# Reordering of the setup stage (constant loads, memory K/V projection, constant transposes) and of the weight prefetches on the sync queue

A Trainium2 kernel in raw Bass, reviewed for correctness before it was run.

## The reference

~~~python
import jax, jax.numpy as jnp
from jax import lax
import numpy as np
D_MODEL = 1024
BATCH = 1
SEQ = 2048
DEPTH = 1
DEC_BATCH = 8
DEC_SEQ = 16
PAST_LEN = 128
CHUNK = 64
D_CONV = 512
CONV_WIDTH = 31
D_SG = 512
SG_HEADS = 4
SG_HEAD_DIM = D_SG // SG_HEADS
SG_CHUNK = 128
D_MIX = D_CONV + D_SG
N_MEM = 256
X_HEADS = 4
X_HEAD_DIM = D_MODEL // X_HEADS
N_GROUPS = 4
EXPERTS_PER_GROUP = 8
N_EXPERTS = N_GROUPS * EXPERTS_PER_GROUP
TOP_K = 2
D_EXPERT = 512
MOE_BLOCK = 128
EPS = 1e-6
kernel_name = "hybrid_conv_sgmlp_memxattn_hmoe_stream_step"
def rms_norm(x, g):
    xf = x.astype(jnp.float32)
    y = xf * lax.rsqrt(jnp.mean(xf * xf, axis=-1, keepdims=True) + EPS)
    return (y * g.astype(jnp.float32)).astype(x.dtype)
def layer_norm(x, g, b):
    xf = x.astype(jnp.float32)
    mu = jnp.mean(xf, axis=-1, keepdims=True)
    var = jnp.mean(jnp.square(xf - mu), axis=-1, keepdims=True)
    y = (xf - mu) * lax.rsqrt(var + EPS) * g.astype(jnp.float32) + b.astype(jnp.float32)
    return y.astype(x.dtype)
def conformer_conv(a_in, a_gate, hist, conv_w, conv_b, ln_g, ln_b):
    a = a_in * jax.nn.sigmoid(a_gate)
    ext = jnp.concatenate([hist.astype(a.dtype), a], axis=1)
    y = lax.conv_general_dilated(
        ext, conv_w[:, None, :].astype(ext.dtype), window_strides=(1,), padding='VALID',
        dimension_numbers=('NWC', 'WIO', 'NWC'), feature_group_count=D_CONV)
    y = jax.nn.silu(layer_norm(y + conv_b.astype(y.dtype), ln_g, ln_b))
    return y, ext[:, -(CONV_WIDTH - 1):]
def spatial_gate(u, v, w_s, b_s):
    B, T, _ = v.shape
    L = min(T, SG_CHUNK)
    mask = jnp.tril(jnp.ones((L, L), dtype=bool))
    w = jnp.where(mask, w_s[:, :L, :L], 0).astype(v.dtype)
    vc = v.reshape(B, T // L, L, SG_HEADS, SG_HEAD_DIM)
    s = jnp.einsum('hij,bcjhd->bcihd', w, vc) + b_s[:, :L].T[:, :, None].astype(v.dtype)
    return u * s.reshape(B, T, D_SG)
def memory_kv(mem, g_mem, w_mk, w_mv):
    B = mem.shape[0]
    m = rms_norm(mem, g_mem)
    k = (m @ w_mk).reshape(B, N_MEM, X_HEADS, X_HEAD_DIM)
    v = (m @ w_mv).reshape(B, N_MEM, X_HEADS, X_HEAD_DIM)
    return k, v
def memory_attend(h, mem_k, mem_v, w_xq, w_xo):
    B, T, _ = h.shape
    q = (h @ w_xq).reshape(B, T, X_HEADS, X_HEAD_DIM)
    s = jnp.einsum('bqhd,bkhd->bhqk', q, mem_k.astype(q.dtype)).astype(jnp.float32) * (X_HEAD_DIM ** -0.5)
    p = jax.nn.softmax(s, axis=-1).astype(q.dtype)
    o = jnp.einsum('bhqk,bkhd->bqhd', p, mem_v.astype(q.dtype)).reshape(B, T, D_MODEL)
    return o @ w_xo
def routed_experts(t, expert, w_eg, w_eu, w_ed):
    n, D = t.shape
    a = n * TOP_K
    flat = expert.reshape(-1)
    order = jnp.argsort(flat)
    sorted_e = flat[order]
    counts = jnp.bincount(flat, length=N_EXPERTS)
    padded = (counts + MOE_BLOCK - 1) // MOE_BLOCK * MOE_BLOCK
    pad_end = jnp.cumsum(padded)
    pad_start = pad_end - padded
    start = jnp.cumsum(counts) - counts
    slot = pad_start[sorted_e] + jnp.arange(a, dtype=jnp.int32) - start[sorted_e]
    n_blocks = -(-a // MOE_BLOCK) + N_EXPERTS
    token_of_slot = jnp.full((n_blocks * MOE_BLOCK,), n, jnp.int32).at[slot].set((order // TOP_K).astype(jnp.int32))
    block_expert = jnp.minimum(
        jnp.searchsorted(pad_end, jnp.arange(n_blocks, dtype=jnp.int32) * MOE_BLOCK, side='right'), N_EXPERTS - 1)
    xs = jnp.concatenate([t, jnp.zeros((1, D), t.dtype)], axis=0)[token_of_slot].reshape(n_blocks, MOE_BLOCK, D)
    def expert_block(args):
        xb, e = args
        return (jax.nn.silu(xb @ w_eg[e]) * (xb @ w_eu[e])) @ w_ed[e]
    ys = lax.map(expert_block, (xs, block_expert)).reshape(-1, D)
    slot_of_assign = jnp.zeros((a,), jnp.int32).at[order].set(slot)
    return ys[slot_of_assign].reshape(n, TOP_K, D)
def hier_moe(h, w_rg, b_rg, w_re, b_re, w_eg, w_eu, w_ed):
    B, T, D = h.shape
    t = h.reshape(-1, D)
    lg = (t @ w_rg).astype(jnp.float32) + b_rg.astype(jnp.float32)
    p_g = jax.nn.softmax(lg, axis=-1)
    g_idx = jnp.argmax(lg, axis=-1)
    g_w = jnp.take_along_axis(p_g, g_idx[:, None], axis=1)
    le = jnp.einsum('nd,gde->nge', t, w_re).astype(jnp.float32) + b_re.astype(jnp.float32)
    le = jnp.take_along_axis(le, g_idx[:, None, None], axis=1)[:, 0]
    top_v, top_i = lax.top_k(le, TOP_K)
    gate = g_w * jax.nn.softmax(top_v, axis=-1)
    expert = (g_idx[:, None] * EXPERTS_PER_GROUP + top_i).astype(jnp.int32)
    y = routed_experts(t, expert, w_eg, w_eu, w_ed)
    return jnp.einsum('nk,nkd->nd', gate.astype(t.dtype), y).reshape(B, T, D)
def trunk_layer(x, conv_hist, mem_k, mem_v, g_mix, w_in, conv_w, conv_b, ln_conv_g, ln_conv_b, ln_v_g, ln_v_b,
                w_sg, b_sg, w_out, g_xattn, w_xq, w_xo, g_ffn, w_rg, b_rg, w_re, b_re, w_eg, w_eu, w_ed):
    h = rms_norm(x, g_mix)
    z = h @ w_in
    a_in, a_gate, u, v = jnp.split(z, [D_CONV, 2 * D_CONV, 2 * D_CONV + D_SG], axis=-1)
    a_out, new_hist = conformer_conv(a_in, a_gate, conv_hist, conv_w, conv_b, ln_conv_g, ln_conv_b)
    v = layer_norm(v, ln_v_g, ln_v_b)
    b_out = spatial_gate(u, v, w_sg, b_sg)
    x = x + jnp.concatenate([a_out, b_out], axis=-1) @ w_out
    x = x + memory_attend(rms_norm(x, g_xattn), mem_k, mem_v, w_xq, w_xo)
    x = x + hier_moe(rms_norm(x, g_ffn), w_rg, b_rg, w_re, b_re, w_eg, w_eu, w_ed)
    return x, new_hist, v
def setup_inputs(seed: int = 0) -> dict:
    key = jax.random.key(seed)
    ks = iter(jax.random.split(key, 40))
    def nrm(shape, scale):
        return jax.random.normal(next(ks), shape, jnp.float32) * scale
    def gain(shape):
        return 1.0 + nrm(shape, 0.02)
    return {
        "x_prompt": nrm((BATCH, SEQ, D_MODEL), 1.0),
        "x_sample": nrm((DEC_BATCH, DEC_SEQ, D_MODEL), 1.0),
        "mem_prompt": nrm((BATCH, N_MEM, D_MODEL), 1.0),
        "state_conv": nrm((DEPTH, DEC_BATCH, CONV_WIDTH - 1, D_CONV), 0.5),
        "cache_mem_k": nrm((DEPTH, DEC_BATCH, N_MEM, X_HEADS, X_HEAD_DIM), 1.0),
        "cache_mem_v": nrm((DEPTH, DEC_BATCH, N_MEM, X_HEADS, X_HEAD_DIM), 1.0),
        "g_mix": gain((DEPTH, D_MODEL)),
        "w_in": nrm((DEPTH, D_MODEL, 2 * D_CONV + 2 * D_SG), D_MODEL ** -0.5),
        "conv_w": nrm((DEPTH, CONV_WIDTH, D_CONV), CONV_WIDTH ** -0.5),
        "conv_b": nrm((DEPTH, D_CONV), 0.02),
        "ln_conv_g": gain((DEPTH, D_CONV)),
        "ln_conv_b": nrm((DEPTH, D_CONV), 0.02),
        "ln_v_g": gain((DEPTH, D_SG)),
        "ln_v_b": nrm((DEPTH, D_SG), 0.02),
        "w_sg": nrm((DEPTH, SG_HEADS, SG_CHUNK, SG_CHUNK), SG_CHUNK ** -0.5),
        "b_sg": 1.0 + nrm((DEPTH, SG_HEADS, SG_CHUNK), 0.1),
        "w_out": nrm((DEPTH, D_MIX, D_MODEL), D_MIX ** -0.5),
        "g_mem": gain((DEPTH, D_MODEL)),
        "w_mk": nrm((DEPTH, D_MODEL, D_MODEL), D_MODEL ** -0.5),
        "w_mv": nrm((DEPTH, D_MODEL, D_MODEL), D_MODEL ** -0.5),
        "g_xattn": gain((DEPTH, D_MODEL)),
        "w_xq": nrm((DEPTH, D_MODEL, D_MODEL), D_MODEL ** -0.5),
        "w_xo": nrm((DEPTH, D_MODEL, D_MODEL), D_MODEL ** -0.5),
        "g_ffn": gain((DEPTH, D_MODEL)),
        "w_router_group": nrm((DEPTH, D_MODEL, N_GROUPS), D_MODEL ** -0.5),
        "b_router_group": nrm((DEPTH, N_GROUPS), 0.01),
        "w_router_expert": nrm((DEPTH, N_GROUPS, D_MODEL, EXPERTS_PER_GROUP), D_MODEL ** -0.5),
        "b_router_expert": nrm((DEPTH, N_GROUPS, EXPERTS_PER_GROUP), 0.01),
        "w_expert_gate": nrm((DEPTH, N_EXPERTS, D_MODEL, D_EXPERT), D_MODEL ** -0.5),
        "w_expert_up": nrm((DEPTH, N_EXPERTS, D_MODEL, D_EXPERT), D_MODEL ** -0.5),
        "w_expert_down": nrm((DEPTH, N_EXPERTS, D_EXPERT, D_MODEL), D_EXPERT ** -0.5),
        "g_final": gain((D_MODEL,)),
    }
def reference(x_prompt, x_sample, mem_prompt, state_conv, cache_mem_k, cache_mem_v, g_mix, w_in, conv_w, conv_b,
              ln_conv_g, ln_conv_b, ln_v_g, ln_v_b, w_sg, b_sg, w_out, g_mem, w_mk, w_mv, g_xattn, w_xq, w_xo,
              g_ffn, w_router_group, b_router_group, w_router_expert, b_router_expert, w_expert_gate,
              w_expert_up, w_expert_down, g_final):
    xp = x_prompt
    xs = x_sample
    conv_p, conv_s, mk_p, mv_p, sgv_s = [], [], [], [], []
    for i in range(DEPTH):
        lw = (g_mix[i], w_in[i], conv_w[i], conv_b[i], ln_conv_g[i], ln_conv_b[i], ln_v_g[i], ln_v_b[i],
              w_sg[i], b_sg[i], w_out[i], g_xattn[i], w_xq[i], w_xo[i], g_ffn[i], w_router_group[i],
              b_router_group[i], w_router_expert[i], b_router_expert[i], w_expert_gate[i], w_expert_up[i],
              w_expert_down[i])
        k_p, v_p = memory_kv(mem_prompt, g_mem[i], w_mk[i], w_mv[i])
        hist0 = jnp.zeros((xp.shape[0], CONV_WIDTH - 1, D_CONV), xp.dtype)
        xp, hist_p, _ = trunk_layer(xp, hist0, k_p, v_p, *lw)
        xs, hist_s, v_s = trunk_layer(xs, state_conv[i], cache_mem_k[i], cache_mem_v[i], *lw)
        conv_p.append(hist_p)
        conv_s.append(hist_s)
        mk_p.append(k_p)
        mv_p.append(v_p)
        sgv_s.append(v_s)
    y_prompt = rms_norm(xp, g_final)
    y_sample = rms_norm(xs, g_final)
    new_state_conv_prompt = jnp.stack(conv_p)
    new_state_conv_sample = jnp.stack(conv_s)
    new_cache_mem_k_prompt = jnp.stack(mk_p)
    new_cache_mem_v_prompt = jnp.stack(mv_p)
    new_state_sg_v_sample = jnp.stack(sgv_s)
    return (y_prompt, y_sample, new_state_conv_prompt, new_state_conv_sample, new_cache_mem_k_prompt,
            new_cache_mem_v_prompt, new_state_sg_v_sample)
_drawn_inputs = setup_inputs
def setup_inputs(seed=0):
    import zlib
    import numpy as np
    out = dict(_drawn_inputs(seed))
    spreads = {}
    factors = {'conv_b': 2.861,
     'ln_conv_g': 3.999,
     'ln_conv_b': 2.869,
     'ln_v_g': 2.89,
     'ln_v_b': 2.861,
     'g_mem': 2.876,
     'g_xattn': 8.0,
     'g_ffn': 2.717,
     'b_router_group': 5.112,
     'b_router_expert': 5.61,
     'g_final': 2.9}
    for name, (base, spread) in spreads.items():
        noise = np.random.default_rng([zlib.crc32(name.encode()), seed]).standard_normal(out[name].shape)
        drawn = base * np.exp(spread * noise) if base else spread * noise
        out[name] = __import__('jax').numpy.asarray(drawn.astype(out[name].dtype))
    for name, factor in factors.items():
        out[name] = (out[name] * factor).astype(out[name].dtype)
    return out
~~~

## The kernel before

This version passed the check below.

Parts that the change does not touch are left out, as marked.

~~~python
from contextlib import ExitStack, contextmanager
import numpy as np
import concourse.bass as bass
from concourse import mybir
F32 = mybir.dt.float32
I32 = mybir.dt.int32
U32 = mybir.dt.uint32
ALU = mybir.AluOpType
ACT = mybir.ActivationFunctionType
X = mybir.AxisListType.X
P = 128
D = 1024
KD = D // P
NT = 17
PT = 16
SEQS, SLEN = 8, 16
DC = 512
CG = DC // P
TAPS = 31
HIST = TAPS - 1
HEADS, HD = 4, 256
NMEM = 256
SCALE = HD ** -0.5
NG, EPG, NE = 4, 8, 32
DE = 512
KE = DE // P
TOK = NT * P
PAIRS = 2 * TOK
CAP = TOK
NBMAX = (PAIRS - NE) // P + NE
EXPERT_COLS = 3 * 4096
SLOTS = 3
EPS = 1e-6
LOW = -3.0e38
class Tile:
# ... lines 36 to 40 left out
    def exists(self, n=NT):
        return not isinstance(self.v, int) or 0 <= self.v < n
def fixed(v):
    return Tile(v, v // 2, v % 2)
def need(eng, sem, value):
    if isinstance(value, int) and value <= 0:
        return
    eng.wait_ge(sem, value)
# ... lines 49 to 57 left out
def build(nc, I, O):
# ... lines 59 to 69 left out
    with top:
        def alloc(stack):
            def sb(name, shape, dt=F32):
                return stack.enter_context(nc.sbuf_tensor(name, shape, dt))
            def pb(name, shape, dt=F32):
                return stack.enter_context(nc.psum_tensor(name, shape, dt))
            def sem(name):
                handle = stack.enter_context(nc.semaphore(name))
# ... lines 78 to 82 left out
        mixa_d = nc.dram_tensor("mixa_scratch", [NT, P, DC], F32, kind="Internal").ap()
        mixb_d = nc.dram_tensor("mixb_scratch", [NT, P, DC], F32, kind="Internal").ap()
        x1_d = nc.dram_tensor("x1_scratch", [NT, P, D], F32, kind="Internal").ap()
        oT_d = nc.dram_tensor("oT_scratch", [NT, P, D], F32, kind="Internal").ap()
        x2_d = nc.dram_tensor("x2_scratch", [NT, P, D], F32, kind="Internal").ap()
        h3_d = nc.dram_tensor("h3_scratch", [TOK + P // 2, D], F32, kind="Internal").ap()
        y_d = nc.dram_tensor("y_scratch", [PAIRS + P, D], F32, kind="Internal").ap()
        table_d = nc.dram_tensor("table_scratch", [NE * CAP, 1], I32, kind="Internal").ap()
        ident = sb("ident", [P, P])
        ones = sb("ones", [P, P])
        lower = sb("lower", [P, P])
        mhalf = sb("mhalf", [P, 1])
        gcol = sb("gcol", [P, 3 * KD])
        pcol = sb("pcol", [P, CG, 34])
        gates = sb("gates", [P, NT, 2])
        total = sb("total", [P, NE])
        W = sb("W", [P, SLOTS * EXPERT_COLS])
        w_in = W[:, 0:16384].rearrange("p (k n) -> p k n", k=KD)
        w_out = W[:, 16384:24576].rearrange("p (k n) -> p k n", k=KD)
        w_xq = W[:, 24576:32768].rearrange("p (k n) -> p k n", k=KD)
        w_xo = W[:, 0:8192].rearrange("p (k n) -> p k n", k=KD)
        w_mk = W[:, 16384:24576].rearrange("p (k n) -> p k n", k=KD)
# ... lines 105 to 109 left out
        win_here = sem("win_here")
        wout_here = sem("wout_here")
        wxq_here = sem("wxq_here")
        wxo_here = sem("wxo_here")
        kv_stack = ExitStack()
        sbk, _, _ = alloc(kv_stack)
        KT = sbk("KT", [P, 8, NMEM])
        V = sbk("V", [P, 2, D])
# ... lines 118 to 122 left out
        bsg_s = sbm("bsg_s", [P, HEADS])
        sext = sbm("sext", [P, CG, SEQS, HIST + SLEN])
        x_p = I["x_prompt"].rearrange("b (t p) d -> (b t) p d", p=P)
        x_s = I["x_sample"].rearrange("b t d -> (b t) d")
        kview = "(k p) n -> p k n"
        def load_x(sp, dst, t):
            if isinstance(t.v, int) and t.v == PT:
                return sp.dma_start(dst, x_s)
            return sp.dma_start(dst, x_p[bass.ds(t.v, 1), :, :].rearrange("a p d -> (a p) d"))
        def row(dram, t):
            return dram[bass.ds(t.v, 1), :, :].rearrange("a p d -> (a p) d")
        with one_stage() as st:
# ... lines 135 to 139 left out
            K = mem
            ss = sb("m_ss", [P, 2])
            rstd = sb("m_rstd", [P, 2])
            prow = memT[0:34, 0:2, :].rearrange("p a b -> p (a b)")
            sgw = sb("sgw", [P, HEADS, P])
            sgw_s = sb("sgw_s", [P, HEADS, P])
            tmp = [sb(f"m_tmp{i}", [P, DC]) for i in range(1)]
            grow = sb("grow", [3 * KD, P])
            prow = sb("prow", [34, DC])
            hrow = sb("hrow", [120, 2, DC])
            pst = [pb(f"m_pst{i}", [P, 8, P]) for i in range(1)]
            psc = [pb(f"m_psc{i}", [P, 4, P]) for i in range(2)]
            psk = [pb(f"m_psk{i}", [P, 512]) for i in range(4)]
            mem_here = sem("mem_here")
            small_here = sem("small_here")
            sg_here = sem("sg_here")
            blocks_here = sem("blocks_here")
            wmk_here = sem("wmk_here")
            wmv_here = sem("wmv_here")
            ident_set = sem("ident_set")
            ident_done = sem("ident_done")
            sgs_zero = sem("sgs_zero")
            sg_masked = sem("sg_masked")
            squares = sem("m_squares")
            eps_added = sem("m_eps")
            rstd_done = sem("m_rstd_done")
            normed = sem("m_normed")
            turned = sem("m_turned")
            memT_done = sem("memT_done")
            kv_psum = sem("kv_psum")
            kv_sbuf = sem("kv_sbuf")
            kt_psum = sem("kt_psum")
            kt_done = sem("kt_done")
            kv_out = sem("kv_out")
            const_psum = sem("const_psum")
            const_done = sem("const_done")
            table_set = sem("table_set")
            table_sent = sem("table_sent")
            hist_out = sem("hist_out")
            tabf = sb("tabf", [P, NE * CAP // P], I32)
            tabm = sb("tabm", [P, NE * CAP // P], I32)
            zrow = sb("zrow", [P // 2, D])
            with nc.Block() as block:
                @block.sync
                def _(sp):
                    sp.dma_start(mem[:], I["mem_prompt"].rearrange("b (m p) d -> p (b m) d", p=P)).then_inc(mem_here, 16)
                    sp.dma_start(w_mk, I["w_mk"][0].rearrange(kview, p=P)).then_inc(wmk_here, 16)
                    sp.dma_start(w_mv, I["w_mv"][0].rearrange(kview, p=P)).then_inc(wmv_here, 16)
                    for n in range(4):
                        sp.dma_start(w_in[:, :, 512 * n:512 * n + 512],
                                     I["w_in"][0][:, 512 * n:512 * n + 512].rearrange(kview, p=P)).then_inc(win_here, 16)
                    for n in range(4):
                        sp.wait_ge(kv_sbuf, n + 1)
                        sp.dma_start(O["k"][P * (n // 2):P * (n // 2) + P, 512 * (n % 2):512 * (n % 2) + 512],
                                     K[:, n // 2, 512 * (n % 2):512 * (n % 2) + 512]).then_inc(kv_out, 16)
                    for n in range(4):
                        sp.wait_ge(kv_sbuf, n + 5)
                        sp.dma_start(O["v"][P * (n // 2):P * (n // 2) + P, 512 * (n % 2):512 * (n % 2) + 512],
                                     V[:, n // 2, 512 * (n % 2):512 * (n % 2) + 512]).then_inc(kv_out, 16)
                    sp.wait_ge(table_set, 4)
                    sp.dma_start(table_d.rearrange("(p q) a -> p (q a)", p=P), tabf[:]).then_inc(table_sent, 16)
                    sp.dma_start(h3_d[TOK:TOK + P // 2, :], zrow[:]).then_inc(table_sent, 16)
                    sp.wait_ge(kt_done, 4)
                    sp.dma_start(w_out, I["w_out"][0].rearrange(kview, p=P)).then_inc(wout_here, 16)
                    sp.dma_start(w_xq, I["w_xq"][0].rearrange(kview, p=P)).then_inc(wxq_here, 16)
                    sp.wait_ge(kv_out, 128)
                    sp.wait_ge(table_sent, 32)
                @block.gpsimd
                def _(pool):
                    pool.memset(ident[:], 0.0).then_inc(ident_set, 1)
                    pool.memset(mhalf[:], -0.5).then_inc(ident_set, 1)
                    pool.memset(ones[:], 1.0).then_inc(ident_set, 1)
                    pool.memset(total[:], 0.0).then_inc(ident_set, 1)
                    pool.memset(zrow[:], 0.0).then_inc(table_set, 1)
                    pool.memset(sgw_s[:], 0.0).then_inc(sgs_zero, 1)
                    pool.iota(tabm[:], [[1, NE * CAP // P]], base=0, channel_multiplier=NE * CAP // P).then_inc(table_set, 1)
                    pool.wait_ge(ident_set, 4)
                    pool.affine_select(out=ident[:], in_=ident[:], compare_op=ALU.not_equal, fill=1.0, base=0,
                                       pattern=[[-1, P]], channel_multiplier=1).then_inc(ident_done, 1)
                    pool.affine_select(out=lower[:], in_=ones[:], compare_op=ALU.is_gt, fill=0.0, base=0,
                                       pattern=[[1, P]], channel_multiplier=-1).then_inc(ident_done, 1)
                    for m in range(2):
                        pool.wait_ge(squares, m + 1)
                        settle(pool)
                        pool.tensor_scalar(rstd[:, m:m + 1], ss[:, m:m + 1], EPS, None, ALU.add).then_inc(eps_added, 1)
                        pool.wait_ge(eps_added, m + 1)
                        pool.tensor_tensor(rstd[:, m:m + 1], rstd[:, m:m + 1], mhalf[:], ALU.pow).then_inc(rstd_done, 1)
                    for n, (w, ready) in enumerate(((sgw, sg_here), (sgw_s, blocks_here))):
                        pool.wait_ge(ready, 16 * (1 if n == 0 else SEQS))
                        pool.affine_select(out=w[:], in_=w[:], compare_op=ALU.is_ge, fill=0.0, base=0,
                                           pattern=[[0, HEADS], [-1, P]], channel_multiplier=1).then_inc(sg_masked, 1)
                @block.scalar
                def _(act):
                    act.dma_start(grow[0:8, :], I["g_mix"][0].rearrange("(k p) -> k p", p=P)).then_inc(small_here, 16)
                    act.dma_start(grow[8:16, :], I["g_xattn"][0].rearrange("(k p) -> k p", p=P)).then_inc(small_here, 16)
                    act.dma_start(grow[16:24, :], I["g_mem"][0].rearrange("(k p) -> k p", p=P)).then_inc(small_here, 16)
                    act.dma_start(prow[0:31, :], I["conv_w"][0]).then_inc(small_here, 16)
                    act.dma_start(prow[31:32, :], I["conv_b"]).then_inc(small_here, 16)
                    act.dma_start(prow[32:33, :], I["ln_conv_g"]).then_inc(small_here, 16)
                    act.dma_start(prow[33:34, :], I["ln_conv_b"]).then_inc(small_here, 16)
                    act.dma_start(hrow[:], I["state_conv"][0].rearrange("(a b) r c -> (b r) a c", a=2)).then_inc(small_here, 16)
                    act.dma_start(sgw[:], I["w_sg"][0].rearrange("h i j -> i h j")).then_inc(sg_here, 16)
                    act.wait_ge(sgs_zero, 1)
                    for s in range(SEQS):
                        r = slice(SLEN * s, SLEN * s + SLEN)
                        act.dma_start(sgw_s[r, :, r], I["w_sg"][0][:, 0:SLEN, 0:SLEN].rearrange("h i j -> i h j")).then_inc(blocks_here, 16)
                    act.dma_start(bsg[:], I["b_sg"][0].rearrange("h i -> i h"), allow_slow_non_contiguous=True).then_inc(small_here, 16)
                    for s in range(SEQS):
                        act.dma_start(bsg_s[SLEN * s:SLEN * s + SLEN, :], I["b_sg"][0][:, 0:SLEN].rearrange("h i -> i h"),
                                      allow_slow_non_contiguous=True).then_inc(small_here, 16)
                    act.dma_start(O["state_s"][:, 0:HIST - SLEN, :], I["state_conv"][0][:, SLEN:HIST, :]).then_inc(hist_out, 16)
                    act.wait_ge(mem_here, 16)
                    for m in range(2):
                        if m:
                            act.wait_ge(turned, 8)
                        act.activation(junk[:], mem[:, m, :], ACT.Square, scale=1 / 32, accum_out=ss[:, m:m + 1]).then_inc(squares, 1)
                        act.wait_ge(rstd_done, m + 1)
                        act.wait_ge(squares, m + 1)
                        act.activation(memn[:], mem[:, m, :], ACT.Copy, scale=rstd[:, m:m + 1]).then_inc(normed, 1)
                        act.wait_ge(const_done, 1)
                        act.wait_ge(turned, 8 * (m + 1))
                        for k in range(KD):
                            act.activation(memT[:, k, P * m:P * m + P], pst[0][:, k, :], ACT.Copy,
                                           scale=gcol[:, 16 + k:17 + k]).then_inc(memT_done, 1)
                    act.wait_ge(hist_out, 16)
                    act.wait_ge(small_here, 16 * 17)
                @block.vector
                def _(dve):
                    dve.wait_ge(table_set, 2)
                    dve.tensor_scalar(tabm[:], tabm[:], P - 1, None, ALU.bitwise_and).then_inc(table_set, 1)
                    dve.wait_ge(table_set, 3)
                    dve.tensor_scalar(tabf[:], tabm[:], float(PAIRS), None, ALU.add).then_inc(table_set, 1)
                    dve.wait_ge(const_psum, 1)
                    dve.tensor_copy(gcol[:], psc[0][:, 0, 0:3 * KD]).then_inc(const_done, 1)
                    dve.wait_ge(const_psum, 2)
                    dve.tensor_copy(pcol[:], psc[1][:, :, 0:34]).then_inc(const_done, 1)
                    for a in range(2):
                        dve.wait_ge(const_psum, 3 + a)
                        dve.tensor_copy(sext[:, :, 4 * a:4 * a + 4, 0:HIST],
                                        psc[a][:, :, 0:120].rearrange("p c (s r) -> p c s r", r=HIST)).then_inc(const_done, 1)
                    dve.wait_ge(const_psum, 5)
                    dve.tensor_copy(sgT[:], psc[0][:]).then_inc(const_done, 1)
                    dve.wait_ge(const_psum, 6)
                    dve.tensor_copy(sgT_s[:], psc[1][:]).then_inc(const_done, 1)
                    for n in range(8):
                        dst = (K if n < 4 else V)[:, n % 4 // 2, 512 * (n % 2):512 * (n % 2) + 512]
                        dve.wait_ge(kv_psum, n + 1)
                        dve.tensor_copy(dst, psk[n % 4][:]).then_inc(kv_sbuf, 1)
                    for n in range(4):
                        dve.wait_ge(kt_psum, n + 1)
                        dve.tensor_copy(KT[:, 4 * (n // 2):4 * (n // 2) + 4, P * (n % 2):P * (n % 2) + P], psk[n][:].rearrange("p (k m) -> p k m", k=4)).then_inc(kt_done, 1)
                @block.tensor
                def _(pe):
                    pe.wait_ge(ident_done, 2)
                    pe.wait_ge(small_here, 16 * 17)
                    pe.transpose(psc[0][:, 0, 0:3 * KD], grow[:], ident[0:3 * KD, 0:3 * KD]).then_inc(const_psum, 1)
                    for c in range(CG):
                        last = pe.transpose(psc[1][:, c, 0:34], prow[:, P * c:P * c + P], ident[0:34, 0:34])
                    last.then_inc(const_psum, 1)
                    for m in range(2):
                        pe.wait_ge(normed, m + 1)
                        if m:
                            pe.wait_ge(memT_done, KD)
                        for k in range(KD):
                            pe.transpose(pst[0][:, k, :], memn[:, P * k:P * k + P], ident[:]).then_inc(turned, 1)
                    for a in range(2):
                        pe.wait_ge(const_done, 1 + a)
                        for c in range(CG):
                            last = pe.transpose(psc[a][:, c, 0:120], hrow[:, a, P * c:P * c + P], ident[0:120, 0:120])
                        last.then_inc(const_psum, 1)
                    for a, w in enumerate((sgw, sgw_s)):
                        pe.wait_ge(const_done, 3 + a)
                        pe.wait_ge(sg_masked, a + 1)
                        for h in range(HEADS):
                            last = pe.transpose(psc[a][:, h, :], w[:, h, :], ident[:])
                        last.then_inc(const_psum, 1)
                    pe.wait_ge(memT_done, 2 * KD)
                    for n in range(8):
                        w = w_mk if n < 4 else w_mv
                        if n % 4 == 0:
                            pe.wait_ge(wmk_here if n < 4 else wmv_here, 16)
                        if n >= 4:
                            pe.wait_ge(kv_sbuf, n - 3)
                        m, c = n % 4 // 2, 512 * (n % 2)
                        for k in range(KD):
                            last = pe.matmul(psk[n % 4][:], memT[:, k, P * m:P * m + P], w[:, k, c:c + 512],
                                             start=(k == 0), stop=(k == KD - 1))
                        last.then_inc(kv_psum, 1)
                    for n in range(4):
                        pe.wait_ge(kv_sbuf, n + 5)
                        for j in range(4):
                            k = 4 * (n // 2) + j
                            last = pe.transpose(psk[n][:, P * j:P * j + P], K[:, n % 2, P * k:P * k + P], ident[:])
                        last.then_inc(kt_psum, 1)
        with one_stage() as st:
            sb, pb, sem = alloc(st)
            x_in = [spare[0]]
            xn = x_in[0]
            hT = [spare[1 + i].rearrange("p (k n) -> p k n", k=KD) for i in range(2)]
            junk = spare[3]
            sig = sb("a_sig", [P, DC])
            a_tok = [sb(f"a_tok{i}", [P, DC]) for i in range(2)]
            stage = [sb(f"a_stage{i}", [P, CG, P]) for i in range(2)]
            aext = sb("aext", [P, CG, HIST + 2 * P])
            yacc = sb("yacc", [P, 2, 2 * P])
            ybuf = sb("ybuf", [P, CG, 2 * P])
            u_sb = sb("a_u", [P, DC])
            vn = sb("a_vn", [P, DC])
            b_tok = sb("a_btok", [P, DC])
            maT = sb("a_maT", [P, CG, P])
            mbT = sb("a_mbT", [P, CG, P])
            gv = sb("gv", [P, DC])
            bv = sb("bv", [P, DC])
# ... lines 353 to 362 left out
            pst = pb("a_pst", [P, 4, P])
            psx = pb("a_psx", [P, CG, P])
            psg = pb("a_psg", [P, HEADS, P])
            psy = pb("a_psy", [P, CG, P])
            names = ("x_here0 v_consts squares eps rstd normed turned hT_done gate_psum val_psum v_psum u_psum tanh_done "
                     "sig_done a_done aT_psum stage_full ext_ready conv_step y_ready vstat vagg veps vrstd vnmr vnormed "
                     "vgain v_done sg_psum u_done b_done bT_psum mb_done mb_out yT_psum ystat yagg yeps yrstd ynmr "
                     "ynormed ynT_psum ma_done ma_out state_out halo").split()
            S = {n: sem("a_" + n) for n in names}
            GATE, VAL, VV, UU = range(4)
            COL = [512, 0, 1536, 1024]
            with nc.Block() as block:
                @block.sync
                def _(sp):
# ... lines 377 to 380 left out
                        load_x(sp, x_in[0][:], t).then_inc(S["x_here0"], 16)
                    def store_b(t):
                        sp.wait_ge(S["mb_done"], t.v + 1)
                        sp.dma_start(row(mixb_d, t), mbT[:].rearrange("p c n -> p (c n)")).then_inc(S["mb_out"], 16)
                    def store_a(t):
                        sp.wait_ge(S["ma_done"], t.v + 1)
                        sp.dma_start(row(mixa_d, t), maT[:].rearrange("p c n -> p (c n)")).then_inc(S["ma_out"], 16)
                    def step(s):
                        if s.exists() and isinstance(s.v, int) and s.v == 0:
                            load(s)
                        if s.at(1).exists():
                            load(s.at(1))
                        if s.at(-1).exists():
                            store_b(s.at(-1))
                        if isinstance(s.v, int) and s.v == PT - 1:
                            sp.wait_ge(S["a_done"], PT)
                            sp.dma_start(O["state_p"], a_tok[1][P - HIST:P, :]).then_inc(S["state_out"], 16)
                        if isinstance(s.v, int) and s.v == PT:
                            sp.wait_ge(S["a_done"], NT)
                            for q in range(SEQS):
                                sp.dma_start(O["state_s"][q, HIST - SLEN:HIST, :], a_tok[0][SLEN * q:SLEN * q + SLEN, :]).then_inc(S["state_out"], 16)
                            sp.wait_ge(S["v_done"], NT)
                            sp.dma_start(O["sgv"], vn[:]).then_inc(S["state_out"], 16)
                        if s.at(-4).exists():
                            store_a(s.at(-4))
# ... lines 406 to 410 left out
                def _(pool):
# ... lines 412 to 427 left out
                    def step(s):
                        if isinstance(s.v, int) and s.v == 0:
                            rms(s)
                            pool.wait_ge(S["v_consts"], 32)
# ... lines 432 to 447 left out
                def _(act):
# ... lines 449 to 464 left out
                    def step(s):
                        if isinstance(s.v, int) and s.v == 0:
                            square(s)
                            norm(s)
# ... lines 469 to 499 left out
                        if t.exists():
                            act.wait_ge(S["ynT_psum"], t.v + 1)
                            need(act, S["ma_out"], 16 * t.v)
                            for c in range(CG):
                                last = act.activation(maT[:, c, :], psx[:, c, :], ACT.Silu, bias=pcol[:, c, 33:34], scale=pcol[:, c, 32:33])
                            last.then_inc(S["ma_done"], 1)
                        if s.exists():
# ... lines 507 to 509 left out
                            act.wait_ge(S["aT_psum"], s.v + 1)
                            if isinstance(s.v, int) and s.v == PT:
                                act.activation(sext[:, :, :, HIST:HIST + SLEN],
                                               psx[:].rearrange("p c (s r) -> p c s r", r=SLEN), ACT.Copy).then_inc(S["stage_full"], 1)
                            else:
                                need(act, S["ext_ready"], 2 * s.half)
                                act.activation(stage[s.par][:], psx[:], ACT.Copy).then_inc(S["stage_full"], 1)
                    def min_tile(v):
                        return v if not isinstance(v, int) else min(v, NT)
                    steps(act, step, 4, 6, 21)
                @block.vector
                def _(dve):
                    def conv(pair_half, first, taps):
                        base = pair_half * (4 * TAPS) + first * TAPS
                        for k in taps:
                            for i in range(2):
# ... lines 526 to 528 left out
                                if k == 0:
                                    need(dve, S["conv_step"], base + i - 1)
                                    ins = dve.tensor_scalar(yacc[:, i, :], src, w, pcol[:, c, 31:32], ALU.mult, ALU.add)
                                else:
                                    dve.wait_ge(S["conv_step"], base + 2 * k - 1 + i)
                                    out = yacc[:, i, :]
# ... lines 535 to 540 left out
                    def conv_sample():
                        base = (PT // 2) * 4 * TAPS
                        for k in range(TAPS):
                            for c in range(CG):
                                w = pcol[:, c, k:k + 1]
                                src = sext[:, c, :, k:k + SLEN]
                                acc = yacc[:, c // 2, P * (c % 2):P * (c % 2) + P].rearrange("p (s r) -> p s r", r=SLEN)
                                if k == 0:
                                    ins = dve.tensor_scalar(acc, src, w, pcol[:, c, 31:32], ALU.mult, ALU.add)
                                else:
                                    dve.wait_ge(S["conv_step"], base + 4 * (k - 1) + c + 1)
                                    out = acc
# ... lines 553 to 559 left out
                    def step(s):
                        static = isinstance(s.v, int)
                        t = s.at(-1)
                        if t.exists():
                            bias = bsg_s if isinstance(t.v, int) and t.v == PT else bsg
                            dve.wait_ge(S["sg_psum"], t.v + 1)
                            dve.wait_ge(S["u_done"], t.v + 1)
# ... lines 567 to 585 left out
                        q = s.at(-2)
                        if q.exists(PT) and s.par == 0:
                            if static and s.v == 2:
                                dve.wait_ge(S["halo"], 1)
                            else:
                                dve.wait_ge(S["conv_step"], q.half * 4 * TAPS)
                                dve.tensor_copy(aext[:, :, 0:HIST], aext[:, :, 2 * P:2 * P + HIST]).then_inc(S["halo"], 1)
# ... lines 593 to 598 left out
                        if q.exists(PT):
                            conv(q.half, 2 * s.par, range(0, 8))
                        if static and s.v == PT + 2:
                            dve.wait_ge(S["stage_full"], NT)
                            dve.wait_ge(S["conv_step"], PT // 2 * 4 * TAPS)
# ... lines 604 to 615 left out
                def _(pe):
                    def turn_x(t, half):
                        pe.wait_ge(S["normed"], t.v + 1)
                        need(pe, S["hT_done"], 2 * t.v + half)
                        for j in range(4):
                            k = 4 * half + j
                            last = pe.transpose(pst[:, j, :], xn[:, P * k:P * k + P], ident[:])
                        last.then_inc(S["turned"], 1)
                    def project(t, bank, done, free):
                        if isinstance(t.v, int) and t.v == 0:
                            pe.wait_ge(win_here, 64)
                        if bank == GATE:
# ... lines 628 to 633 left out
                    def turn_y(t):
                        if isinstance(t.v, int) and t.v == PT:
                            pe.wait_ge(S["conv_step"], PT // 2 * 4 * TAPS + CG * TAPS)
                        else:
                            pe.wait_ge(S["conv_step"], (t.half + 1) * 4 * TAPS)
                        need(pe, S["ynormed"], t.v)
                        for c in range(CG):
                            last = pe.transpose(psy[:, c, :], ybuf[:, c, P * t.par:P * t.par + P], ident[:])
                        last.then_inc(S["yT_psum"], 1)
                    def step(s):
                        if isinstance(s.v, int) and s.v == 0:
                            turn_x(s, 0)
                            turn_x(s, 1)
# ... lines 647 to 649 left out
                        if t.exists():
                            w = sgT_s if isinstance(t.v, int) and t.v == PT else sgT
                            pe.wait_ge(S["v_done"], t.v + 1)
                            need(pe, S["b_done"], t.v)
# ... lines 654 to 662 left out
                        if t.exists():
                            pe.wait_ge(S["b_done"], t.v + 1)
                            pe.wait_ge(S["stage_full"], t.v + 1)
                            for c in range(CG):
                                last = pe.transpose(psx[:, c, :], b_tok[:, P * c:P * c + P], ident[:])
                            last.then_inc(S["bT_psum"], 1)
                        if s.at(1).exists():
# ... lines 670 to 675 left out
                        if t.exists():
                            pe.wait_ge(S["ynormed"], t.v + 1)
                            if s.at(-1).exists():
                                pe.wait_ge(S["mb_done"], s.v)
                            else:
                                pe.wait_ge(S["mb_done"], NT)
                                need(pe, S["ma_done"], t.v)
                            for c in range(CG):
                                last = pe.transpose(psx[:, c, :], yn[:, P * c:P * c + P], ident[:])
                            last.then_inc(S["ynT_psum"], 1)
                        if s.exists():
# ... lines 687 to 689 left out
                            need(pe, S["mb_done"], s.v)
                            for c in range(CG):
                                last = pe.transpose(psx[:, c, :], a_tok[s.par][:, P * c:P * c + P], ident[:])
                            last.then_inc(S["aT_psum"], 1)
                    steps(pe, step, 4, 6, 21)
# ... lines 695 to 698 left out
        with one_stage() as st:
            sb, pb, sem = alloc(st)
            mixT = [sb(f"b_mixT{i}", [P, 2, CG, P]) for i in range(2)]
            x_in = sb("b_x", [P, D])
            x1 = [sb(f"b_x1{i}", [P, D]) for i in range(2)]
# ... lines 704 to 720 left out
            S = {n: sem("b_" + n) for n in names}
            mix_here = [sem(f"b_mix_here{i}") for i in range(2)]
            x1_out = [sem(f"b_x1_out{i}") for i in range(2)]
            with nc.Block() as block:
                @block.sync
                def _(sp):
# ... lines 727 to 732 left out
                    def step(s):
                        if isinstance(s.v, int) and s.v == 0:
                            load(s)
                        if s.at(1).exists():
                            load(s.at(1))
                        if isinstance(s.v, int) and s.v == 0:
                            sp.dma_start(w_xo, I["w_xo"][0].rearrange(kview, p=P)).then_inc(wxo_here, 16)
                        if s.exists():
                            sp.wait_ge(S["x1_done"], s.v + 1)
# ... lines 742 to 823 left out
                def _(pe):
                    pe.wait_ge(wout_here, 16)
                    pe.wait_ge(wxq_here, 16)
                    def step(s):
                        if s.exists():
# ... lines 829 to 879 left out
        with one_stage() as st:
# ... lines 881 to 896 left out
            S = {n: sem("s_" + n) for n in ("ka_psum kb_psum ka_done kb_done s_psum o_psum sT_done s_back max_done nb_done "
# ... lines 898 to 1003 left out
        with one_stage() as st:
# ... lines 1005 to 1051 left out
            S = {n: sem("r_" + n) for n in names}
# ... lines 1053 to 1057 left out
            with nc.Block() as block:
# ... lines 1059 to 1220 left out
                def _(pe):
# ... lines 1222 to 1228 left out
                    def step(s):
# ... lines 1230 to 1249 left out
                        if t.exists():
# ... lines 1251 to 1253 left out
                            pe.matmul(psk[:, 0:NE], lower[:], picked[t.par][:], start=True, stop=False)
                            pe.matmul(psk[:, 0:NE], ones[:], total[:], start=False, stop=True).then_inc(S["rank_psum"], 1)
                    steps(pe, step, 2, 7, NT + 2)
        NB = NBMAX + 4
# ... lines 1258 to 1262 left out
        with one_stage() as st:
# ... lines 1264 to 1281 left out
            with nc.Block() as block:
                @block.tensor
                def _(pe):
                    pe.matmul(psc[:, 0:NE], ones[:], total[:], start=True, stop=True).then_inc(counted, 1)
                @block.gpsimd
                def _(pool):
# ... lines 1288 to 1321 left out
        with one_stage() as st:
# ... lines 1323 to 1338 left out
            S = {n: sem("e_" + n) for n in names}
# ... lines 1340 to 1358 left out
            with nc.Block() as block:
# ... lines 1360 to 1454 left out
                def _(pe):
# ... lines 1456 to 1487 left out
                    def down(t):
# ... lines 1489 to 1491 left out
                        for n in range(2):
                            for k in range(KE):
                                last = pe.matmul(psy[:, 512 * n:512 * n + 512], hT[:, k, :],
                                                 W[:, bass.ds(base + 8192 + 1024 * k + 512 * n, 512)], start=(k == 0), stop=(k == KE - 1))
                            last.then_inc(S["blocks_left" if n else "y_psum"], 1)
                    turn_x(fixed(0))
                    block_steps(pe, nb, [(-1, turn_h), (0, gate_up), (1, turn_x), (-1, down)])
        with one_stage() as st:
# ... lines 1500 to 1508 left out
            S = {n: sem("f_" + n) for n in "gl_here first second squares eps rstd out_done".split()}
# ... lines 1510 to 1514 left out
            with nc.Block() as block:
# ... lines 1516 to 1534 left out
                def _(act):
                    act.dma_start(gl[:], I["g_final"].rearrange("(a d) -> a d", a=1).partition_broadcast(P).rearrange("p a d -> p (a d)")).then_inc(S["gl_here"], 16)
                    def store(t):
                        act.wait_ge(S["out_done"], t.v + 1)
                        dst = O["y_s"].rearrange("b t d -> (b t) d") if isinstance(t.v, int) and t.v == PT else \
                            y_p[bass.ds(t.v, 1), :, :].rearrange("a p d -> (a p) d")
                        act.dma_start(dst, out[t.par][:]).then_inc(out_sent[t.par], 16)
                    def step(s):
                        if s.exists():
# ... lines 1544 to 1574 left out
_INS = ["x_prompt", "x_sample", "mem_prompt", "state_conv", "cache_mem_k", "cache_mem_v", "g_mix", "w_in", "conv_w", "conv_b",
# ... lines 1576 to 1578 left out
_OUTS = {"y_p": (1, 2048, D), "y_s": (SEQS, SLEN, D), "state_p": (HIST, DC), "state_s": (SEQS, HIST, DC),
         "k": (NMEM, D), "v": (NMEM, D), "sgv": (P, DC)}
def kernel(**inputs):
# ... lines 1582 to 1585 left out
    for name in _INS:
        a = np.ascontiguousarray(inputs[name])
        arrays[f"in_{name}"] = a
        I[name] = nc.dram_tensor(f"in_{name}", a.shape, mybir.dt.from_np(a.dtype), kind="ExternalInput").ap()
    for name, shape in _OUTS.items():
        O[name] = nc.dram_tensor(f"out_{name}", shape, F32, kind="ExternalOutput").ap()
# ... lines 1592 to 1597 left out
~~~

## The change

The setup stage should reach the memory K/V projections sooner. The three gain rows get their own semaphore, so the first transpose no longer waits for all small constants, and the convolution, history and spatial-gate transposes move behind the K/V work on TensorE and VectorE. The large sync-queue loads go out one after another so that the operand needed first gets the DMA bandwidth. The loads of `w_out` and `w_xq` move into step 1 of the mixing stage, since they are first used one stage later.

~~~diff
--- before.py
+++ after.py
@@ -150,8 +150,9 @@
             pst = [pb(f"m_pst{i}", [P, 8, P]) for i in range(1)]
             psc = [pb(f"m_psc{i}", [P, 4, P]) for i in range(2)]
             psk = [pb(f"m_psk{i}", [P, 512]) for i in range(4)]
             mem_here = sem("mem_here")
+            grow_here = sem("grow_here")
             small_here = sem("small_here")
             sg_here = sem("sg_here")
             blocks_here = sem("blocks_here")
             wmk_here = sem("wmk_here")
@@ -182,10 +183,13 @@
             with nc.Block() as block:
                 @block.sync
                 def _(sp):
                     sp.dma_start(mem[:], I["mem_prompt"].rearrange("b (m p) d -> p (b m) d", p=P)).then_inc(mem_here, 16)
+                    sp.wait_ge(mem_here, 16)
                     sp.dma_start(w_mk, I["w_mk"][0].rearrange(kview, p=P)).then_inc(wmk_here, 16)
+                    sp.wait_ge(wmk_here, 16)
                     sp.dma_start(w_mv, I["w_mv"][0].rearrange(kview, p=P)).then_inc(wmv_here, 16)
+                    sp.wait_ge(wmv_here, 16)
                     for n in range(4):
                         sp.dma_start(w_in[:, :, 512 * n:512 * n + 512],
                                      I["w_in"][0][:, 512 * n:512 * n + 512].rearrange(kview, p=P)).then_inc(win_here, 16)
                     for n in range(4):
@@ -198,11 +202,8 @@
                                      V[:, n // 2, 512 * (n % 2):512 * (n % 2) + 512]).then_inc(kv_out, 16)
                     sp.wait_ge(table_set, 4)
                     sp.dma_start(table_d.rearrange("(p q) a -> p (q a)", p=P), tabf[:]).then_inc(table_sent, 16)
                     sp.dma_start(h3_d[TOK:TOK + P // 2, :], zrow[:]).then_inc(table_sent, 16)
-                    sp.wait_ge(kt_done, 4)
-                    sp.dma_start(w_out, I["w_out"][0].rearrange(kview, p=P)).then_inc(wout_here, 16)
-                    sp.dma_start(w_xq, I["w_xq"][0].rearrange(kview, p=P)).then_inc(wxq_here, 16)
                     sp.wait_ge(kv_out, 128)
                     sp.wait_ge(table_sent, 32)
                 @block.gpsimd
                 def _(pool):
@@ -229,11 +230,11 @@
                         pool.affine_select(out=w[:], in_=w[:], compare_op=ALU.is_ge, fill=0.0, base=0,
                                            pattern=[[0, HEADS], [-1, P]], channel_multiplier=1).then_inc(sg_masked, 1)
                 @block.scalar
                 def _(act):
-                    act.dma_start(grow[0:8, :], I["g_mix"][0].rearrange("(k p) -> k p", p=P)).then_inc(small_here, 16)
-                    act.dma_start(grow[8:16, :], I["g_xattn"][0].rearrange("(k p) -> k p", p=P)).then_inc(small_here, 16)
-                    act.dma_start(grow[16:24, :], I["g_mem"][0].rearrange("(k p) -> k p", p=P)).then_inc(small_here, 16)
+                    act.dma_start(grow[0:8, :], I["g_mix"][0].rearrange("(k p) -> k p", p=P)).then_inc(grow_here, 16)
+                    act.dma_start(grow[8:16, :], I["g_xattn"][0].rearrange("(k p) -> k p", p=P)).then_inc(grow_here, 16)
+                    act.dma_start(grow[16:24, :], I["g_mem"][0].rearrange("(k p) -> k p", p=P)).then_inc(grow_here, 16)
                     act.dma_start(prow[0:31, :], I["conv_w"][0]).then_inc(small_here, 16)
                     act.dma_start(prow[31:32, :], I["conv_b"]).then_inc(small_here, 16)
                     act.dma_start(prow[32:33, :], I["ln_conv_g"]).then_inc(small_here, 16)
                     act.dma_start(prow[33:34, :], I["ln_conv_b"]).then_inc(small_here, 16)
@@ -261,17 +262,24 @@
                         for k in range(KD):
                             act.activation(memT[:, k, P * m:P * m + P], pst[0][:, k, :], ACT.Copy,
                                            scale=gcol[:, 16 + k:17 + k]).then_inc(memT_done, 1)
                     act.wait_ge(hist_out, 16)
-                    act.wait_ge(small_here, 16 * 17)
+                    act.wait_ge(small_here, 16 * 14)
                 @block.vector
                 def _(dve):
                     dve.wait_ge(table_set, 2)
                     dve.tensor_scalar(tabm[:], tabm[:], P - 1, None, ALU.bitwise_and).then_inc(table_set, 1)
                     dve.wait_ge(table_set, 3)
                     dve.tensor_scalar(tabf[:], tabm[:], float(PAIRS), None, ALU.add).then_inc(table_set, 1)
                     dve.wait_ge(const_psum, 1)
                     dve.tensor_copy(gcol[:], psc[0][:, 0, 0:3 * KD]).then_inc(const_done, 1)
+                    for n in range(8):
+                        dst = (K if n < 4 else V)[:, n % 4 // 2, 512 * (n % 2):512 * (n % 2) + 512]
+                        dve.wait_ge(kv_psum, n + 1)
+                        dve.tensor_copy(dst, psk[n % 4][:]).then_inc(kv_sbuf, 1)
+                    for n in range(4):
+                        dve.wait_ge(kt_psum, n + 1)
+                        dve.tensor_copy(KT[:, 4 * (n // 2):4 * (n // 2) + 4, P * (n % 2):P * (n % 2) + P], psk[n][:].rearrange("p (k m) -> p k m", k=4)).then_inc(kt_done, 1)
                     dve.wait_ge(const_psum, 2)
                     dve.tensor_copy(pcol[:], psc[1][:, :, 0:34]).then_inc(const_done, 1)
                     for a in range(2):
                         dve.wait_ge(const_psum, 3 + a)
@@ -280,40 +288,19 @@
                     dve.wait_ge(const_psum, 5)
                     dve.tensor_copy(sgT[:], psc[0][:]).then_inc(const_done, 1)
                     dve.wait_ge(const_psum, 6)
                     dve.tensor_copy(sgT_s[:], psc[1][:]).then_inc(const_done, 1)
-                    for n in range(8):
-                        dst = (K if n < 4 else V)[:, n % 4 // 2, 512 * (n % 2):512 * (n % 2) + 512]
-                        dve.wait_ge(kv_psum, n + 1)
-                        dve.tensor_copy(dst, psk[n % 4][:]).then_inc(kv_sbuf, 1)
-                    for n in range(4):
-                        dve.wait_ge(kt_psum, n + 1)
-                        dve.tensor_copy(KT[:, 4 * (n // 2):4 * (n // 2) + 4, P * (n % 2):P * (n % 2) + P], psk[n][:].rearrange("p (k m) -> p k m", k=4)).then_inc(kt_done, 1)
                 @block.tensor
                 def _(pe):
                     pe.wait_ge(ident_done, 2)
-                    pe.wait_ge(small_here, 16 * 17)
+                    pe.wait_ge(grow_here, 48)
                     pe.transpose(psc[0][:, 0, 0:3 * KD], grow[:], ident[0:3 * KD, 0:3 * KD]).then_inc(const_psum, 1)
-                    for c in range(CG):
-                        last = pe.transpose(psc[1][:, c, 0:34], prow[:, P * c:P * c + P], ident[0:34, 0:34])
-                    last.then_inc(const_psum, 1)
                     for m in range(2):
                         pe.wait_ge(normed, m + 1)
                         if m:
                             pe.wait_ge(memT_done, KD)
                         for k in range(KD):
                             pe.transpose(pst[0][:, k, :], memn[:, P * k:P * k + P], ident[:]).then_inc(turned, 1)
-                    for a in range(2):
-                        pe.wait_ge(const_done, 1 + a)
-                        for c in range(CG):
-                            last = pe.transpose(psc[a][:, c, 0:120], hrow[:, a, P * c:P * c + P], ident[0:120, 0:120])
-                        last.then_inc(const_psum, 1)
-                    for a, w in enumerate((sgw, sgw_s)):
-                        pe.wait_ge(const_done, 3 + a)
-                        pe.wait_ge(sg_masked, a + 1)
-                        for h in range(HEADS):
-                            last = pe.transpose(psc[a][:, h, :], w[:, h, :], ident[:])
-                        last.then_inc(const_psum, 1)
                     pe.wait_ge(memT_done, 2 * KD)
                     for n in range(8):
                         w = w_mk if n < 4 else w_mv
                         if n % 4 == 0:
@@ -330,8 +317,23 @@
                         for j in range(4):
                             k = 4 * (n // 2) + j
                             last = pe.transpose(psk[n][:, P * j:P * j + P], K[:, n % 2, P * k:P * k + P], ident[:])
                         last.then_inc(kt_psum, 1)
+                    pe.wait_ge(small_here, 16 * 14)
+                    for c in range(CG):
+                        last = pe.transpose(psc[1][:, c, 0:34], prow[:, P * c:P * c + P], ident[0:34, 0:34])
+                    last.then_inc(const_psum, 1)
+                    for a in range(2):
+                        pe.wait_ge(const_done, 1 + a)
+                        for c in range(CG):
+                            last = pe.transpose(psc[a][:, c, 0:120], hrow[:, a, P * c:P * c + P], ident[0:120, 0:120])
+                        last.then_inc(const_psum, 1)
+                    for a, w in enumerate((sgw, sgw_s)):
+                        pe.wait_ge(const_done, 3 + a)
+                        pe.wait_ge(sg_masked, a + 1)
+                        for h in range(HEADS):
+                            last = pe.transpose(psc[a][:, h, :], w[:, h, :], ident[:])
+                        last.then_inc(const_psum, 1)
         with one_stage() as st:
             sb, pb, sem = alloc(st)
             x_in = [spare[0]]
             xn = x_in[0]
@@ -389,8 +391,11 @@
                         if s.exists() and isinstance(s.v, int) and s.v == 0:
                             load(s)
                         if s.at(1).exists():
                             load(s.at(1))
+                        if isinstance(s.v, int) and s.v == 1:
+                            sp.dma_start(w_out, I["w_out"][0].rearrange(kview, p=P)).then_inc(wout_here, 16)
+                            sp.dma_start(w_xq, I["w_xq"][0].rearrange(kview, p=P)).then_inc(wxq_here, 16)
                         if s.at(-1).exists():
                             store_b(s.at(-1))
                         if isinstance(s.v, int) and s.v == PT - 1:
                             sp.wait_ge(S["a_done"], PT)
~~~

## The check

The check is the build for the chip, then a run in the instruction-level simulator with its race detector on. The run must end, and the outputs must be finite and agree with the reference within bounds. The ways it can end:

A. it passes
B. a data race: two accesses to the same memory (SBUF, PSUM or DRAM) that nothing orders, a PSUM bank conflict among them
C. a semaphore race: a wait that different increments can meet, or an increment or clear that is not ordered with a wait and can change what the wait sees
D. deadlock or hang: instructions wait on each other for ever, whether the build finds the cycle, the simulator stops, or the run times out
E. NaN or inf turns up in an output or on the way
F. wrong values: finite, but they differ from the reference by more than the check allows
G. a read of memory that was never written or still holds another tile's data, or an access out of bounds
H. the build refuses the kernel: no space, an operand or instruction that the hardware rules do not allow, or a check of the builder such as low-precision accumulation
I. the chip stops the program with an error

## The review, before the run

Semaphore counts come first. `small_here` used to collect 17 DMAs. Three `grow` loads now go to `grow_here`, and `pe.wait_ge(grow_here, 48)` waits for all three. What remains is four into `prow`, one into `hrow`, one into `bsg` and eight into `bsg_s`, which is 14. Both remaining waits say `16 * 14`, so each needs every increment. The DMA page of the Trainium skill says only the full count proves that data has landed, and no wait here accepts a partial one.

`const_psum` and `const_done` must still pair up after the reorder. TensorE raises `const_psum` for gains (1), `prow` (2), history (3, 4) and gate weights (5, 6). VectorE takes them in that order and raises `const_done` 1 to 6.
- History transposes wait for `1 + a`: `gcol` has left `psc[0]`, and `pcol` has left `psc[1]`.
- Gate transposes wait for `3 + a`, the two `sext` copies.
- The first write of `psc[1]` has no earlier reader.

Deadlock: VectorE now blocks in the K/V loop before `const_psum` 2. The K/V path needs only `const_done` 1 (ScalarE's gain), `normed`, `memT_done` and the weight semaphores. None depends on the moved transposes. GpSimd's `sg_masked` needs ScalarE's loads and its own earlier work, with its waits for `squares`. The new sync waits on `mem_here`, `wmk_here` and `wmv_here` wait only for DMAs already issued.

PSUM: `pst` takes two banks, `psc` two and `psk` four, eight in all. Reuse of `psk` is unchanged: groups 4 to 7 wait for `kv_sbuf` `n - 3`, and the K transposes wait for `n + 5`. K is complete by 5.

Aliases: `prow` is now read after `memT` is written, and one line sets `prow = memT[0:34, 0:2, :]`. A later line rebinds it with `sb("prow", [34, DC])` before any DMA is built, so the alias is dead. `hrow`, `sgw`, `sgw_s` and `grow` are separate allocations. `K = mem` is overwritten only after both normalisations have read `mem`, because the matmuls wait for `memT_done` 16.

Moved loads: `w_out` covers columns 16384 to 24576, where `w_mk` sat; `w_xq` covers 24576 to 32768. The old guard `kt_done` is gone, so the stage boundary now orders TensorE's reads against these writes. The earlier version already let both loads run through the mixing stage, since only the next stage waits for `wout_here` and `wxq_here`. Nothing in that stage can therefore be using these columns.

The guard `isinstance(s.v, int) and s.v == 1` must fire exactly once. `store_a(s.at(-4))` depends on steps 0 to 3 being static, and the visible calls read `steps(..., 4, 6, 21)`, so step 1 is static. In the dynamic loop the test is false. If it never fired, TensorE would hang in the next stage.

Least trust: the end of the setup stage. The last VectorE instruction is now the `sgT_s` copy from `psc[1]`. Nobody waits for `const_done` 5 or 6, nor for `kt_done`. Before, sync's `kt_done` wait followed all VectorE work. Now the stage exit alone must order these copies before the next stage reads `sgT_s` or reuses the bank. The PSUM page of the Trainium skill says a drain waits for the engine to go idle, while a plain sequencer increment does not. The exit code is not shown. Every stage reuses the freed SBUF and PSUM addresses of the one before, so a draining all-engine barrier is the natural reading.

Numerics are untouched: same operands, same accumulation order. One extra semaphore and no extra SBUF are unlikely to break the build here.

Chances: A 0.91, B 0.04, C 0.01, D 0.015, E 0.003, F 0.007, G 0.007, H 0.006, I 0.002.

Forecast: A

## The result

The version passed the check.

## Which parts matter

Each of these was run through the same check:

- the change without its part at lines 233 to 265 (from `act.dma_start(grow[0:8, :], I["g_mix"][0].rearrange("(k p) -> k p", p=`) of the kernel before: deadlocked ("DeadlockException: Deadlock detected! / simulate(): machine quiescent with 35 timeline(s) still parked — deadlock: /   core 0 I-103: parked on SemWait { wait: SyncWait { sync_type: semaphore, id: 117, ant_name: Some("m_squares"), wait_mode: sem_ge_imm, wait_value: Some(2), wait_reg: None }, receive_overhead_ns: 8 }")
- the change without its part at lines 274 to 290 (from `dve.wait_ge(const_psum, 2)`) of the kernel before: deadlocked ("DeadlockException: Deadlock detected! / simulate(): machine quiescent with 52 timeline(s) still parked — deadlock: /   core 0 I-182: parked on SemWait { wait: SyncWait { sync_type: semaphore, id: 128, ant_name: Some("const_psum"), wait_mode: sem_ge_imm, wait_value: Some(2), wait_reg: None }, receive_overhead_ns: 7 }")
- the change without its part at lines 334 to 393 (from `with one_stage() as st:`) of the kernel before: deadlocked ("DeadlockException: Deadlock detected! / simulate(): machine quiescent with 10 timeline(s) still parked — deadlock: /   core 0 I-206: parked on SemWait { wait: SyncWait { sync_type: semaphore, id: 128, ant_name: Some("const_psum"), wait_mode: sem_ge_imm, wait_value: Some(2), wait_reg: None }, receive_overhead_ns: 7 }")

## Why

The change moves work along several in-order queues at once. The result holds because each queue's new order still agrees with the queues it waits on. Three runs with a part left out show where that agreement is needed.

**Gain rows.** Three loads into `grow` now end in `.then_inc(grow_here, 16)`, and TensorE waits with `pe.wait_ge(grow_here, 48)`. With the ScalarE part left out, those loads still raise `small_here`, so nothing raises `grow_here`. TensorE stops before its first transpose and `const_psum` stays 0. VectorE stops at `dve.wait_ge(const_psum, 1)`. ScalarE, in its pass for m = 0, stops at `act.wait_ge(const_done, 1)`, which stands before the second `ACT.Square`. GpSimd, at m = 1, waits for `squares` to reach 2. That is the parked wait the tool prints, on `m_squares`; the missing `grow_here` increments are the root.

**Remaining constants.** After the split, `small_here` collects four loads into `prow`, one into `hrow`, one into `bsg` and eight into `bsg_s`. That is 14 DMAs, and both remaining waits say `16 * 14`. A wait left at `16 * 17` could never be met (not run). A smaller one on TensorE could let a transpose read before its row had landed (not run).

**K/V against the constant transposes.** TensorE now does the K/V work before it raises `const_psum` to 2. Group n = 4 of its matmuls first waits for `kv_sbuf` 1, through `pe.wait_ge(kv_sbuf, n - 3)`, because the four `psk` banks are in use again. VectorE raises `kv_sbuf` in its own K/V loop, so that loop must stand before `dve.wait_ge(const_psum, 2)`. With the VectorE part left out it stands after. VectorE then waits for `const_psum` 2, which lies behind group 4 on TensorE, while group 4 waits for a copy that lies behind VectorE's wait. The run deadlocked, with a wait for `const_psum` 2 printed.

**The transposes in their new place.** With the part at lines 334 to 393 left out, the `prow`, history and gate transposes are gone from TensorE. Nothing raises `const_psum` past 1, and VectorE stops at the same wait, now after its K/V work.

**Bank reuse.** The order inside `psc` is unchanged. The history transposes wait for `const_done` `1 + a`: `gcol` has left `psc[0]`, and `pcol` has left `psc[1]`. The gate transposes wait for `3 + a`, the two `sext` copies.

**Moved weight loads.** `w_out` overwrites columns 16384 to 24576, which held `w_mk`. The `kt_done` wait that guarded this is gone, and the loads are now issued in the next stage. The full run ended, so `pe.wait_ge(wout_here, 16)` and `pe.wait_ge(wxq_here, 16)` were met and the step-1 guard did fire. The race detector found nothing unordered across the stage boundary.

**Not settled.** The third run removes the transposes and the two moved loads together and stops before the loads could matter, so it says nothing about them. No run isolates the new sync waits between the large loads. The stage exit code is left out above; that it orders the last VectorE copies before the next stage rests on the passing run alone.

## On a chip

The simulator pass does not show that the serialised loads and earlier K/V work save any time on a chip; nothing shown measures that. For the loads whose semaphores the change altered, the waits `grow_here` 48 and `small_here` `16 * 14` ask for the full count, which the DMA page of the Trainium skill gives as the proof that data has landed. How the stage exit drains the engines on a chip rests on code that is left out above.

## The review in hindsight

The forecast was right. Two steps decided it: the recount of `small_here` to 14 DMAs, and the walk through `const_psum` and `const_done` in the new order of both engines, ending in "None depends on the moved transposes." Two of the runs with a part left out print a wait that this walk covers, `const_psum` 2; the root of the other, the missing `grow_here` increments, belongs to the semaphore count.

There is one real gap. The deadlock paragraph lists what the K/V path needs as `const_done` 1, `normed`, `memT_done` and the weight semaphores. It leaves out `kv_sbuf`, by which TensorE's groups 4 to 7 depend on VectorE. The PSUM paragraph does name that wait, but only as bank protection. It is the very wait that closes the cycle when VectorE's order is not moved along with TensorE's, as the second run shows. Putting it in the deadlock list would have shown why the two moves form a pair.

The review gave least trust to the stage exit. The passing run found no race there, and the left-out code makes caution there fair.

## What to carry to other kernels

When work is reordered on one in-order engine queue, write its waits and increments beside those of every partner queue and check that both orders agree; moving TensorE's side without VectorE's deadlocked here. Count a bank-reuse wait such as `kv_sbuf` as a dependence in the deadlock check too. When loads are split from one semaphore to another, change the increments and every wait together and recount the DMAs left on the old one.
